# A change to a kernel

A Trainium2 kernel in raw Bass. Each change is traced through the code before it is run; then its result is given, and at the end why.

## The inputs

From the reference program:

~~~python
D_MODEL = 1024
BATCH = 1
SEQ = 256
DEPTH = 1
CHUNK = 64
D_CONV = D_MODEL
CONV_WIDTH = 31
D_SGU = D_MODEL
SGU_BLOCK = 128
SGU_GROUPS = 8
SGU_GROUP_DIM = D_SGU // SGU_GROUPS
D_IN = 2 * D_CONV + 2 * D_SGU + 2 * D_MODEL
SPLITS = (D_CONV, 2 * D_CONV, 2 * D_CONV + 2 * D_SGU, 2 * D_CONV + 2 * D_SGU + D_MODEL)
N_EXPERTS = 32
TOP_K = 4
D_EXPERT = D_MODEL
SWIGLU_LIMIT = 7.0
SWIGLU_ALPHA = 1.702
MOE_BLOCK = 128
LN_EPS = 1e-5
DEEPNORM_ALPHA = float((2 * DEPTH) ** 0.25)
DEEPNORM_BETA = float((8 * DEPTH) ** -0.25)
DEPTH_2 = 2
N_MIXERS = 2
N_POOL_LAYERS = (DEPTH_2 + 1) // 2
N_GDN_LAYERS = DEPTH_2 // 2
PLE_DIM = 256
D_FF = 4 * D_MODEL
POOL_WINDOWS = (2, 4, 8, 16)
N_POOL_GROUPS = len(POOL_WINDOWS)
POOL_GROUP = D_MODEL // N_POOL_GROUPS
GDN_HEADS = 8
GDN_HEAD_DIM = 128
GDN_KEY_DIM = GDN_HEADS * GDN_HEAD_DIM
GDN_VAL_DIM = GDN_HEADS * GDN_HEAD_DIM
GDN_CONV_DIM = 2 * GDN_KEY_DIM + GDN_VAL_DIM
CONV_WIDTH_2 = 4
RMS_EPS = 1e-6
L2_EPS = 1e-6
def setup_inputs(seed=0):
    out = dict(first_inputs(seed))
    for name, value in second_inputs(seed + 1).items():
        if name != "x":
            out[name + "_2"] = value
    return out
def setup_inputs(seed=0):
    import zlib
    import numpy as np
    out = dict(_drawn_inputs(seed))
    spreads = {}
    factors = {'b_mod': 4.473,
     'b_in': 8.0,
     'conv_b': 8.0,
     'ln_a_g': 8.0,
     'ln_a_b': 33.121,
     'b_a': 23.851,
     'ln_v_g': 8.0,
     'ln_v_b': 38.342,
     'b_s': 7.676,
     'b_b': 25.721,
     'b_out': 8.0,
     'b_router': 22.125,
     'b_gu': 8.0,
     'b_dn': 8.0,
     'post2_b': 3.048,
     'pool_b_2': 4.198,
     'gdn_norm_w_2': 25.824,
     'ple_gate_b_2': 8.0}
    for name, (base, spread) in spreads.items():
        noise = np.random.default_rng([zlib.crc32(name.encode()), seed]).standard_normal(out[name].shape)
        drawn = base * np.exp(spread * noise) if base else spread * noise
        out[name] = __import__('jax').numpy.asarray(drawn.astype(out[name].dtype))
    for name, factor in factors.items():
        out[name] = (out[name] * factor).astype(out[name].dtype)
    return out
~~~

## The kernel

This version passes the check below. Parts that the changes do not touch are left out, as marked.

~~~python
from contextlib import ExitStack
import concourse.bass as bass
from concourse import mybir
F32 = mybir.dt.float32
F32R = mybir.dt.float32r
BF16 = mybir.dt.bfloat16
I32 = mybir.dt.int32
ALU = mybir.AluOpType
ACT = mybir.ActivationFunctionType
AX = mybir.AxisListType
P = 128
BANKS = 8
BANK = 512
# ... lines 14 to 29 left out
def build(nc, A, out):
    S, D = A["x"].shape[1], A["x"].shape[2]
# ... lines 32 to 36 left out
    NE = A["w_router"].shape[2]
# ... lines 38 to 50 left out
    with ctx:
# ... lines 52 to 58 left out
        area_base = -(-nc.sbuf_base // 32) * 32
        area = sb("area", [P, 11 * 2048])
        area_r = nc.alloc_sbuf_tensor_at("area_r", [P, 11 * 2048], F32R, offset=area_base)
        apad = sb("apad", [P, ND, PADC + S])
        norm_bc = sb("norm_bc", [P, 2 * D])
        gain_bc, bias_bc = norm_bc[:, 0:D], norm_bc[:, D:2 * D]
        g2_bc = sb("g2_bc", [P, D])
        cols = sb("cols", [P, BANK])
        ident = sb("ident", [P, P])
        ones = sb("ones", [P, P])
        minus_half = sb("minus_half", [P, 8])
        before = sb("before", [P, P])
        upto = sb("upto", [P, P])
        chunk_ones = sb("chunk_ones", [P, P])
        decay_mask = sb("decay_mask", [P, P])
        level = sb("level", [P, 6, P])
        slot_row = sb("slot_row", [P, NBLK, 2, BLK])
        slot_int = g2_bc[:, 0:NBLK * 2 * BLK].bitcast(I32)
        inv_pos = sb("inv_pos", [P, 16])
        expert_hot = sb("expert_hot", [96, NE + 1], BF16)
        expert_sel = sb("expert_sel", [96, BLK], BF16)
        cond = sb("cond", [P, ND, 32])
        modc = sb("modc", [P, 48])
        sc1p = sb("sc1p", [P, ND])
        sc2p = sb("sc2p", [P, ND])
        stats = sb("stats", [P, NT, NH, 6])
        mv = sb("mv", [P, NT, 2])
        rstd = sb("rstd", [P, NT])
        w_router = sb("w_router_sb", [P, ND, NE])
        router_bc = sb("router_bc", [P, NE])
        rt = sb("rt", [P, 10, NT, NE])
        top8 = sb("top8", [P, NT, 8])
        rsum = sb("rsum", [P, NT])
        counts = sb("counts", [1, NE], I32)
        gateT = sb("gateT", [NE, S])
        place = sb("place", [P, NT, NE + 3])
        gate_of = sb("gate_of", [P, NT, NE])
        sm = sb("sm", [P, 16, NT, HEADS])
        alog_bc = sb("alog_bc", [P, HEADS])
        dt_bc = sb("dt_bc", [P, HEADS])
        normw_bc = sb("normw_bc", [P, P])
        w_ba = rt[:, 0:2, :, :].rearrange("p i t (k n) -> p (i t k) n", n=2 * HEADS)
        banks = [ctx.enter_context(nc.psum_tensor(f"bank{i}", [P, BANK], F32)) for i in range(BANKS)]
        def a(i, w=1):
            return area[:, i * 2048:(i + w) * 2048]
        def feat(i):
            return a(i).rearrange("p (m t) -> p m t", t=S)
        def tok(i):
            return a(i).rearrange("p (t d) -> p t d", d=D)
        def half(i, j):
            return area[:, i * 2048 + j * 1024:i * 2048 + (j + 1) * 1024].rearrange("p (h d) -> p h d", d=P)
        def feat_r(i):
            return area_r[:, i * 2048:(i + 1) * 2048].rearrange("p (m t) -> p m t", t=S)
        def tok_r(i):
            return area_r[:, i * 2048:(i + 1) * 2048].rearrange("p (t d) -> p t d", d=D)
        x_tok = tok(0)
        X_HIGH, X_LOW = 1, 9
        HID = 2
        HID_HIGH = (10, 7, 8, X_HIGH)
        def unit(w, kq, c):
            return w[UK * P * kq:UK * P * (kq + 1), BANK * c:BANK * (c + 1)].rearrange("(k p) n -> p k n", p=P)
        def fours(w, cs):
            return [unit(w, kq, c) for c0 in cs for kq in range(2) for c in range(c0, c0 + 4)]
        def slabs(w, cs):
            return [unit(w, kq, c) for c in cs for kq in range(w.shape[0] // (UK * P))]
        w_mod, w_in = A["w_mod"][0], A["w_in"][0]
        gdn_in, gdn_out = A["gdn_w_in_2"][0], A["gdn_w_out_2"][0]
        C = D // BANK
        stream = []
        def add(name, units):
            stream.extend((name, u) for u in units)
        mod2_halves = fours(w_mod, (4, 8))
        def add_slab(name, w, c):
            add(name, slabs(w, (c,)))
# ... lines 133 to 141 stand in the diff
        add_slab("v_1", w_in, 3 * C + 1)
        add_mod2(1)
        add_mod2(2)
        add_slab("u_0", w_in, 2 * C)
        add_mod2(3)
        add_slab("u_1", w_in, 2 * C + 1)
        add_slab("g_a_0", w_in, 4 * C)
        add_slab("g_a_1", w_in, 4 * C + 1)
        add_slab("g_b_0", w_in, 5 * C)
        add_slab("g_b_1", w_in, 5 * C + 1)
        add("w_b", slabs(A["w_b"][0], range(C)))
        add("w_a", slabs(A["w_a"][0], range(C)))
        add("w_out", slabs(A["w_out"][0], range(C)))
        PRE = len(stream)
        for i in range(2):
            if i == 1:
                add("qkv", slabs(gdn_in, range(0, 3 * C)))
                add("z", slabs(gdn_in, range(3 * C, 4 * C)))
                add("gdn_out", slabs(gdn_out, range(C)))
            add(f"gate{i}", slabs(A["ple_gate_w_2"][i], range(C)))
            add(f"w1_{i}", slabs(A["mlp_w1_2"][i], range(DFF // BANK)))
            add(f"w2_{i}", [unit(A["mlp_w2_2"][i], kq, c) for kq in range(DFF // (UK * P)) for c in range(C)])
        first_unit = {}
        for n, (name, _) in enumerate(stream):
            first_unit.setdefault(name, n)
        DN_ORDER = (0, 2, 1, 3)
        NGU, NU = ND, ND + len(DN_ORDER)
        GU_SLOTS = tuple(range(NGU))
        DN_SLOTS = ((8, 9, 10, 11), (12, 13, 14, 15))
        slot_area = [ring[:, u, :, :].rearrange("p k n -> p (k n)") for u in range(RING)] + \
                    [a(9), a(10), a(5), a(8), a(1), a(4), a(6), a(7), norm_bc[:, :]]
        ER = NU + len(DN_SLOTS[1])
        PRE_SLOTS = dict(mod1=tuple(range(8)), a_gate_0=(8, 9), a_gate_1=(0, 1), a_val_0=(2, 3), a_val_1=(0, 1),
                         v_0=(2, 3), v_1=(0, 1), u_0=(2, 3), u_1=(0, 1), g_a_0=(2, 3), g_a_1=(0, 1),
                         g_b_0=(2, 3), g_b_1=(0, 1), w_b=(2, 3, 0, 1), w_a=(4, 5, 6, 7), w_out=(8, 9, 10, 11),
# ... lines 177 to 183 stand in the diff
            for i in range(len(PRE_SLOTS[name])):
                used_at[first_unit[name] + i] = len(used_at) + 1
        for name in PRE_PARTS:
            for i in range(2):
                split_at[first_unit[name] + i] = len(split_at)
        split_unit_of = {i: n for n, i in split_at.items()}
        def pair_slots(i):
            return RING2 + 2 * (i % SPLITS), RING2 + 2 * (i % SPLITS) + 1
        pre_slot, pre_landed, pre_loads, held = {}, {}, [0] * len(slot_area), {}
        slot_freed, pair_freed = {}, {}
        for n in range(PRE):
            slot = PRE_SLOTS[stream[n][0]][n - first_unit[stream[n][0]]]
            pre_slot[n] = slot
            slot_freed[n] = held.get(slot)
            pre_loads[slot] += 1
            pre_landed[n] = 16 * pre_loads[slot]
            if n in split_at:
                i = split_at[n]
                held[slot] = ("split", i + 1)
                pair_freed[i] = [held[x] for x in pair_slots(i) if x in held]
                for x in pair_slots(i):
                    held[x] = ("used", used_at[n])
            else:
                held[slot] = ("used", used_at[n])
        def expert_slot(j, u):
            return GU_SLOTS[u] if u < NGU else DN_SLOTS[j][u - NGU]
        def expert_landed(g, j, u):
            earlier = pre_loads[expert_slot(j, u)]
            if u < NGU:
                return g * (16 * EG) + 16 * (earlier + j + 1)
            return g * 16 + 16 * (earlier + 1)
        load_order = [(0, u) for u in range(NGU)] + [(0, u) for u in range(NGU, NU)]
        for e in range(1, NE):
            load_order += [(e, u) for u in range(NGU, NU)] + [(e, u) for u in range(NGU)]
        LATE = {name: n - PRE for name, n in first_unit.items() if n >= PRE}
        def slot_of(n):
            return pre_slot[n] if n < PRE else (n - PRE) % RING2
        def landed_count(n):
            if n < PRE:
                return pre_landed[n]
            return 16 * (pre_loads[slot_of(n)] + NE + (n - PRE) // RING2 + 1)
        def unit_high(i):
            return ring_r[:, RING2 + 2 * (i % SPLITS), :, :]
        def unit_low(i):
            return ring_r[:, RING2 + 2 * (i % SPLITS) + 1, :, :]
        assert RING2 + 2 * SPLITS == RING
        def split_unit(eng, i, part):
            raw = ring[:, i % RING2, :, :]
            if part == "high":
                eng.wait_ge(w_full[i % RING2], landed_count(PRE + i))
                eng.wait_ge(w_used, PRE + NU * NE + max(i - SPLITS + 1, 0))
                nc.scalar.activation(unit_high(i), raw, ACT.Copy).then_inc(w_high, 1)
            else:
                eng.wait_ge(w_high, i + 1)
                nc.vector.tensor_tensor(unit_low(i), raw, unit_high(i), ALU.subtract).then_inc(w_split, 1)
        def split_early(eng, i, part):
            n = split_unit_of[i]
            raw = ring[:, slot_of(n), :, :]
            if part == "high":
                eng.wait_ge(w_full[slot_of(n)], landed_count(n))
                for kind, count in pair_freed[i]:
                    eng.wait_ge(w_used if kind == "used" else early_split, count)
                nc.scalar.activation(unit_high(i), raw, ACT.Copy).then_inc(early_high, 1)
            else:
                eng.wait_ge(early_high, i + 1)
                nc.vector.tensor_tensor(unit_low(i), raw, unit_high(i), ALU.subtract).then_inc(early_split, 1)
        class EarlySplitter:
            def __init__(self, eng, part):
                self.eng, self.part, self.next = eng, part, 0
            def below(self, end):
                for i in range(self.next, end):
                    split_early(self.eng, i, self.part)
                self.next = max(self.next, end)
        class Splitter:
            def __init__(self, eng, part):
                self.eng, self.part, self.next = eng, part, 0
            def below(self, end):
                for i in range(self.next, min(end, len(stream) - PRE)):
                    split_unit(self.eng, i, self.part)
                self.next = max(self.next, end)
        first_group, total = {}, [0]
        def group(name, n, align=None):
            while align is not None and total[0] % BANKS != align:
# ... lines 267 to 274 stand in the diff
        group("moe", 4, align=0)
        group("pooled", 4)
        group("pool_tok", 4)
        for i in range(2):
            if i == 1:
                group("x4T", 4)
                for s in range(6):
                    group(f"qkv{s}", 2)
                    if s:
                        group(f"qkvT{s - 1}", 2)
                group("z0", 2)
                group("ba", 1)
                group("qkvT5", 2)
                def ahead(n, *names):
                    for name, k in (("g_col", 1), ("g_row", 2), ("kT", 2), ("qT", 2), ("kbT", 2), ("AT", 2),
                                    ("qkT", 2), ("oT", 2)):
                        if name in names:
                            group(f"{name}.{n}", k)
                ahead(0, "kT", "qT")
                group("z1", 2)
                ahead(0, "g_col", "g_row", "kbT", "AT", "qkT")
                beside = {2: ("g_col", "g_row", "kT"), 3: ("qT", "kbT"), 4: ("AT",), 5: ("qkT",)}
                for n in range(NT):
                    group(f"X1.{n}", 2)
                    for s in range(1, 6):
                        group(f"T{s}.{n}", 2)
                        group(f"XX{s}.{n}", 4 if s < 5 else 2)
                        if n == 0 and s in beside:
                            ahead(1, *beside[s])
                        if n == 1 and s == 4:
                            ahead(0, "oT")
                    group(f"u.{n}", 2)
                    group(f"wT.{n}", 2)
                    for c in range(2):
                        if 2 * n + c > 0:
                            group(f"wS.{n}.{c}", 2)
                        if 2 * n + c < 3:
                            group(f"S.{n}.{c}", 2)
                        group(f"o.{n}.{c}", 2)
                group("gdn_out", 4)
                ahead(1, "oT")
            group(f"xT_{i}", 4)
            group(f"pT_{i}", 1)
            group(f"gate_{i}", 4)
            group(f"proj_{i}", 4)
            group(f"w1_{i}", 2 * DFF // BANK)
            group(f"w2_{i}", 4)
        def G(name, i=0):
            return first_group[name] + i
        def bank(g):
            return banks[g % BANKS]
        used, at = {}, [0] * BANKS
        order = []
        for name, g0 in first_group.items():
            order.append((name, g0))
        names = [n for n, _ in order]
        sizes = {}
        for j, (name, g0) in enumerate(order):
            nxt = order[j + 1][1] if j + 1 < len(order) else total[0]
            sizes[name] = nxt - g0
        sizes["gateT"] = 1
        for name in names:
            for g in range(first_group[name], first_group[name] + sizes[name]):
                at[g % BANKS] += 1
                used[g] = at[g % BANKS]
        bank_full = [sem(f"bank_full{i}") for i in range(BANKS)]
        bank_free = [sem(f"bank_free{i}") for i in range(BANKS)]
        def claim(pe, g):
            if used[g] > 1:
                pe.wait_ge(bank_free[g % BANKS], used[g] - 1)
        def full(eng, g):
            eng.wait_ge(bank_full[g % BANKS], used[g])
        def emptied(eng, g):
            eng.wait_ge(bank_free[g % BANKS], used[g])
        def fills(ins, g):
            ins.then_inc(bank_full[g % BANKS], 1)
        def empties(ins, g):
            ins.then_inc(bank_free[g % BANKS], 1)
        w_full = [sem(f"w_full{u}") for u in range(len(slot_area))]
        early_high, early_split = sem("early_high"), sem("early_split")
        h_high, h_low = sem("h_high"), sem("h_low")
        w_used = sem("w_used")
        w_high, w_split = sem("w_high"), sem("w_split")
        x_high = sem("x_high")
        alpha_done = sem("alpha_done")
        hid_high = sem("hid_high")
        root_asked, root_given = sem("root_asked"), sem("root_given")
        x_in = sem("x_in")
        packs_in = sem("packs_in")
        ws_in = sem("ws_in")
        rows_in = sem("rows_in")
        bc_in = sem("bc_in")
        bc_used = sem("bc_used")
        b_out_in = sem("b_out_in")
        b_s_in = sem("b_s_in")
        g1_ready = sem("g1_ready")
        late_in = sem("late_in")
        consts = sem("consts")
        pool_step = sem("pool_step")
        dve_step = sem("dve_step")
        act_step = sem("act_step")
        conv_step = sem("conv_step")
        mix_biased = sem("mix_biased")
        cond_ready = sem("cond_ready")
        wsT_ready = sem("wsT_ready")
        mod1_ready = sem("mod1_ready")
        hid_ready = sem("hid_ready")
        mod2_ready = sem("mod2_ready")
        xn_ready = sem("xn_ready")
        conv_ready = sem("conv_ready")
        v_ready = sem("v_ready")
        m_ready = sem("m_ready")
        route_ready = sem("route_ready")
        bgu_ready = sem("bgu_ready")
        areas_free = sem("areas_free")
        moe_pe, moe_dve, moe_act = sem("moe_pe"), sem("moe_dve"), sem("moe_act")
        diag_ready = sem("diag_ready")
        scaled = sem("scaled")
        alpha_x = sem("alpha_x")
        gate_biased = sem("gate_biased")
        ffn_in = sem("ffn_in")
        windows_ready = sem("windows_ready")
        x_ready = sem("x_ready")
        cpad_ready = sem("cpad_ready")
        silu_ready = sem("silu_ready")
        conv4_ready = sem("conv4_ready")
        gdn_dve = sem("gdn_dve")
        gdn_act = sem("gdn_act")
        u_ready = sem("u_ready")
        next_ready, g_row_exp = sem("next_ready"), sem("g_row_exp")
        pe_mark = sem("pe_mark")
        out_done = sem("out_done")
        COL, c0 = {}, 0
        for name, n in (("c", ND), ("b_mod", 48), ("b_in", 48), ("conv_b", ND), ("ln_a_g", ND), ("ln_a_b", ND),
                        ("b_a", ND), ("b_b", ND), ("b_out", ND),
                        ("gdn_conv", 3 * ND * GTAPS), ("conv_w", TAPS * ND)):
            COL[name] = c0
            c0 += n
        assert c0 <= BANK
# ... lines 414 to 416 left out
        ws_raw, wsT = half(9, 0), half(9, 1)
        mod_row = area[:, 9 * 2048:9 * 2048 + 1024].rearrange("p (r n) -> p r n", n=BANK)
        row8 = area[0:1, 10 * 2048:10 * 2048 + D]
        def col(name, i):
            return cols[:, COL[name] + i:COL[name] + i + 1]
# ... lines 422 to 495 left out
        def experts(eng, steps, overflow, last_block):
            head = {eng.engine: 0} if steps is PE else None
# ... lines 498 to 507 left out
        FIRST = [b for b in range(BANKS // 2, BANKS) if b != G("gateT") % BANKS][:2]
# ... lines 509 to 555 left out
        def _(pool):
# ... lines 557 to 620 left out
            pool.wait_ge(w_used, used_at[first_unit["mod2_3"] + 3])
# ... lines 622 to 625 left out
            for e in range(4):
                emptied(pool, G("convT", e))
                emptied(pool, G("mix", e))
# ... lines 629 to 685 left out
        def _(pe):
# ... lines 687 to 704 left out
            def feature_major(name, gname, xT, n_slab, first=0, unit0=0):
                n0 = first_unit[name] + unit0
# ... lines 707 to 721 left out
            def token_major(name, gname, lhs, n_slab, bias=None, first=0):
                n0 = first_unit[name]
                for s in range(n_slab):
                    u = [unit_ready(n0 + 2 * s), unit_ready(n0 + 2 * s + 1)]
                    for t in range(NT):
                        g = G(gname, NT * (first + s) + t)
                        claim(pe, g)
                        if bias is not None:
                            mm(bank(g)[:, :], ones[0:1, :], bias[0:1, BANK * (first + s):BANK * (first + s + 1)],
                               start=True, stop=False)
                        for k in range(ND):
                            ins = mm(bank(g)[:, :], lhs(k, t), u[k // UK][:, k % UK, :],
                                     start=k == 0 and bias is None, stop=k == ND - 1)
# ... lines 735 to 754 left out
            def feature_major_early(name, gname, xs, gi, x_half=lambda h: None):
                feature_major_parts(lambda h: early_unit(split_at[first_unit[name] + h]), gname, xs, gi, x_half)
# ... lines 757 to 759 left out
                    x_half(h)
                    u = unit_parts(h)
                    for q in range(2):
                        if h == 0:
                            claim(pe, gs[q])
                        for m in range(2):
                            c = (2 * q + m) * P
                            for k in range(UK):
                                ins = three(bank(gs[q])[:, m * S:(m + 1) * S],
                                            parts_of(u, k, slice(c, c + P)),
                                            parts_of(xs, UK * h + k, slice(None)),
                                            h == 0 and m == 0 and k == 0, h == 1 and m == 1 and k == UK - 1)
                        if h == 1:
                            fills(ins, gs[q])
                    if h == 0:
                        ins.then_inc(w_used, 1)
                    else:
                        owed[0] = True
            def token_major_late(name, gname, lhs, n_slab, bias=None):
                for s in range(n_slab):
                    for h in range(2):
                        u = late_unit(LATE[name] + 2 * s + h)
                        for t in range(NT):
                            g = G(gname, NT * s + t)
                            if h == 0:
                                claim(pe, g)
                                if bias is not None:
                                    mm(bank(g)[:, :], ones[0:1, :], bias[0:1, BANK * s:BANK * (s + 1)],
                                       start=True, stop=False)
                            for k in range(UK):
                                ins = three(bank(g)[:, :], lhs(UK * h + k, t),
                                            parts_of(u, k, slice(None)),
                                            h == 0 and k == 0 and bias is None, h == 1 and k == UK - 1)
                            if h == 1:
                                fills(ins, g)
                        if h == 0:
                            ins.then_inc(w_used, 1)
                    owed[0] = True
            xs = (feat_r(X_HIGH), feat_r(X_LOW))
            def x_parts(k, t):
                return parts_of(xs, k, slice(t * P, (t + 1) * P))
            def tokens_of(xT):
                return lambda k, t: xT[:, k, t * P:(t + 1) * P]
            def to_features(gname, src, ready, done):
                for t in range(NT):
                    pe.wait_ge(ready, done + t + 1)
                    for q in range(4):
                        g = G(gname, q)
                        if t == 0:
                            claim(pe, g)
                        for m in range(2):
                            ins = mm(bank(g)[:, m * S + t * P:m * S + (t + 1) * P],
                                     src[:, t, (2 * q + m) * P:(2 * q + m + 1) * P], ident[:, :],
                                     is_transpose=True, start=True, stop=True)
                            settle(ins)
                        if t == NT - 1:
                            fills(ins, g)
            def to_tokens(gname, src, wait=None):
                for hf in range(NH):
                    for t in range(NT):
                        if wait:
                            wait(hf)
                        transposed(G(gname, NT * hf + t),
                                   [(src[:, 4 * hf + m, t * P:(t + 1) * P], m * P) for m in range(4)])
            pe.wait_ge(consts, 1)
            pe.wait_ge(packs_in, 16 * 12)
            g = G("cols")
            claim(pe, g)
            c = 0
            for i, r in enumerate(PACK_ROWS):
                ins = mm(bank(g)[:, c:c + r], packs[0:r, i, :], ident[0:r, 0:r], is_transpose=True,
                         start=True, stop=True)
                c += r
            fills(ins, g)
            pe.wait_ge(ws_in, 16)
# ... lines 835 to 841 stand in the diff
                for k in range(UK):
                    for j in range(4):
                        ins = mm(bank(g)[32 * j:32 * j + 32, :], cond[:, UK * kq + k, :], u[j][:, k, :],
                                 start=kq == 0 and k == 0, stop=kq == 1 and k == UK - 1)
                        settle(ins)
                        if k == UK - 1 and not (kq == 1 and j == 3):
                            ins.then_inc(w_used, 1)
                if kq == 1:
                    fills(ins, g)
# ... lines 851 to 871 stand in the diff
            token_major("v_0", "v", tokens_of(hT), 1, bias=row8)
            mod2_part(2)
            token_major("v_1", "v", tokens_of(hT), 1, bias=row8, first=1)
            mod2_part(3)
            feature_major_early("u_0", "u", h_parts, 0)
            feature_major_early("u_1", "u", h_parts, 2)
            modulation_rows("mod2", 2)
            feature_major_early("g_a_0", "g_a", h_parts, 0)
            feature_major_early("g_a_1", "g_a", h_parts, 2)
            feature_major_early("g_b_0", "g_b", h_parts, 0)
            pe.wait_ge(v_ready, NT)
            pe.wait_ge(wsT_ready, 1)
            vt = tok(4)
            for q in range(4):
                g = G("mix", q)
                claim(pe, g)
                for m in range(2):
                    gr = 2 * q + m
                    for t in range(NT):
                        ins = mm(bank(g)[:, m * S + t * P:m * S + (t + 1) * P],
                                 vt[:, t, gr * P:(gr + 1) * P], wsT[:, gr, :], start=True, stop=True)
                        settle(ins)
                fills(ins, g)
            feature_major("g_b_1", "g_b", hT, 1, first=1)
            for q in range(4):
                emptied(pe, G("mix", q))
            feature_major("w_b", "w_b", feat(5), 1)
            pe.wait_ge(conv_ready, 1)
            to_tokens("convT", feat(3))
            feature_major("w_b", "w_b", feat(5), 1, first=1, unit0=2)
            to_features("yaT", tok(8), xn_ready, NT)
            for q in range(4):
                emptied(pe, G("yaT", q))
            feature_major("w_a", "w_a", feat(2), C)
            pe.wait_ge(diag_ready, 1)
            for q in range(4):
                g = G("gates_bc", q)
                claim(pe, g)
                for i in range(4):
                    ins = mm(bank(g)[:, i * P:(i + 1) * P], ones[:, :], gate_diag[:, 4 * q + i, :],
                             start=True, stop=True)
                    settle(ins)
                fills(ins, g)
            pe.wait_ge(m_ready, 4)
            token_major("w_out", "w_out", tokens_of(feat(6)), C)
            to_features("h2T", tok(3), xn_ready, 2 * NT)
            h2T = feat(1)
            pe.wait_ge(rows_in, 48)
            g = G("router")
            claim(pe, g)
            for t in range(NT):
                for k in range(ND):
                    if t == 0 and k % 2 == 0:
                        emptied(pe, G("h2T", k // 2))
                    ins = mm(bank(g)[:, t * NE:(t + 1) * NE], h2T[:, k, t * P:(t + 1) * P], w_router[:, k, :],
                             start=k == 0, stop=k == ND - 1)
            fills(ins, g)
            to_tokens("h2_tok", h2T)
            pe.wait_ge(route_ready, 2)
            g = G("pos")
            claim(pe, g)
            sel = R["sel"]
            mm(bank(g)[:, 0:NE], before[:, :], sel[:, 0, :], start=True, stop=True)
            mm(bank(g)[:, NE:2 * NE], before[:, :], sel[:, 1, :], start=True, stop=False)
            mm(bank(g)[:, NE:2 * NE], ones[:, :], sel[:, 0, :], start=False, stop=True)
            mm(bank(g)[0:1, 2 * NE:3 * NE], ones[:, 0:1], sel[:, 0, :], start=True, stop=False)
            ins = mm(bank(g)[0:1, 2 * NE:3 * NE], ones[:, 0:1], sel[:, 1, :], start=False, stop=True)
            fills(ins, g)
            pe.wait_ge(route_ready, 3)
            transposed(G("gateT"), [(gate_of[:, t, 0:NE], t * P) for t in range(NT)])
            for q in range(4):
                emptied(pe, G("h2_tok", q))
            emptied(pe, G("pos"))
            bX, bG, bU, bT = banks[4], banks[5], banks[6], banks[7]
            def step(ins):
# ... lines 947 to 1024 left out
            emptied(pe, G("gateT"))
            pe.wait_ge(route_ready, 4)
            pe.wait_ge(bgu_ready, 1)
            for i in range(4):
                t, hf = i // NH, i % NH
                ins = mm(banks[i][:, :], gateT[:, t * P:(t + 1) * P], b_dn_sb[:, hf * BANK:(hf + 1) * BANK],
# ... lines 1031 to 1323 left out
            for n_unit in range(SPLITS):
                out_part(n_unit, 0)
            o_transposed(1, lambda q: dve_step_ready())
            for q in range(2):
                emptied(pe, G("oT.1", q))
                out_part(q, 1)
            out_part(2, 1)
            out_part(3, 0)
            out_part(3, 1)
            ffn(1)
        @block.scalar
        def _(act):
            f = nc.scalar.activation
            n = [0]
            def link(ins):
                n[0] += 1
                ins.then_inc(act_step, 1)
                act.wait_ge(act_step, n[0])
            def load(dst, src, s):
                act.dma_start(dst, src).then_inc(s, 16)
            load(x_tok, A["x"][0].rearrange("(t p) d -> p t d", p=P), x_in)
            r = 0
            for v in (A["c"][0], A["b_mod"][0], A["b_in"][0], A["conv_b"][0], A["ln_a_g"][0], A["ln_a_b"][0]):
                k = v.shape[0] // P
                load(packs[r:r + k, 0, :], rows(v), packs_in)
                r += k
            r = 0
            for v in (A["b_a"][0], A["b_b"][0], A["b_out"][0]):
                load(packs[r:r + ND, 1, :], rows(v), packs_in)
                r += ND
            load(packs[0:96, 2, :], A["gdn_conv_2"][0].rearrange("j (m n) -> (j m) n", n=P), packs_in)
            cw = A["conv_w"][0].rearrange("j (m n) -> (j m) n", n=P)
            load(packs[0:P, 3, :], cw[0:P, :], packs_in)
            load(packs[0:PACK_ROWS[4], 4, :], cw[P:TAPS * ND, :], packs_in)
            load(ws_raw, A["w_s"][0].rearrange("g i j -> i g j"), ws_in)
            load(w_router[:, :, :], A["w_router"][0].rearrange("(k p) e -> p k e", p=P), rows_in)
            load(router_bc[:, :], A["b_router"][0:1, :].to_broadcast([P, NE]), rows_in)
            emptied(act, G("cols"))
            f(cond[:, :, :], cols[:, COL["c"]:COL["c"] + ND].unsqueeze(2).to_broadcast([P, ND, 32]), ACT.Silu)\
                .then_inc(cond_ready, 1)
            load(row8, A["b_in"][0:1, 3 * D:4 * D], rows_in)
            load(b_s_bc.rearrange("p g i -> p (g i)"),
                 A["b_s"][0].rearrange("(o g) i -> o (g i)", o=1).to_broadcast([P, D]), b_s_in)
            early = EarlySplitter(act, "high")
            g = G("mod1")
            full(act, g)
            empties(f(mod_row[:, 0, :], bank(g)[:, :], ACT.Copy), g)
            early.below(1)
            def pairs(gname, fn, qs=range(4)):
                for q in qs:
                    g = G(gname, q)
                    full(act, g)
                    for m in range(2):
                        ins = fn(2 * q + m, bank(g)[:, m * S:(m + 1) * S])
                    empties(ins, g)
            act.wait_ge(mod1_ready, 1)
            for q in range(4):
                g = G("hT", q)
                full(act, g)
                for m in (2 * q, 2 * q + 1):
                    ins = f(feat_r(1)[:, m, :], bank(g)[:, m % 2 * S:(m % 2 + 1) * S], ACT.Identity,
                            bias=modc[:, m:m + 1], scale=sc1p[:, m:m + 1])
                ins.then_inc(h_high, 1)
            early.below(4)
            def gate_a(m, ps):
                return f(feat(3)[:, m, :], ps, ACT.Sigmoid, bias=col("b_in", ND + m))
            def gelu_u(m, ps):
                return f(feat(5)[:, m, :], ps, ACT.Gelu, bias=col("b_in", 2 * ND + m))
            def sigmoid_a(m, ps):
                return f(feat(6)[:, m, :], ps, ACT.Sigmoid, bias=col("b_in", 4 * ND + m))
            def sigmoid_b(m, ps):
                return f(feat(7)[:, m, :], ps, ACT.Sigmoid, bias=col("b_in", 5 * ND + m))
            def gelu_v(s):
                for t in range(NT):
                    g = G("v", NT * s + t)
# ... lines 1399 to 1405 stand in the diff
            pairs("a_gate", gate_a, (0, 1))
            early.below(7)
            pairs("a_gate", gate_a, (2, 3))
            early.below(8)
            modulation_row(0)
            gelu_v(0)
            early.below(10)
            gelu_v(1)
            modulation_row(1)
            early.below(13)
            pairs("u", gelu_u, (0, 1))
            early.below(15)
            pairs("u", gelu_u, (2, 3))
            early.below(17)
            pairs("g_a", sigmoid_a, (0, 1))
            early.below(18)
            pairs("g_a", sigmoid_a, (2, 3))
            pairs("g_b", sigmoid_b)
            for hf in range(NH):
                for t in range(NT):
                    g = G("convT", NT * hf + t)
                    full(act, g)
                    empties(f(tok(8)[:, t, hf * BANK:(hf + 1) * BANK], bank(g)[:, :], ACT.Copy), g)
            pairs("yaT", lambda m, ps: f(feat(2)[:, m, :], ps, ACT.Silu, bias=col("ln_a_b", m),
                                         scale=col("ln_a_g", m)))
            for q in range(4):
                g = G("gates_bc", q)
                full(act, g)
                if q < 2:
                    for i in range(4):
                        emptied(act, G("yaT", i))
                    empties(f(g1_bc[:, q * BANK:(q + 1) * BANK], bank(g)[:, :], ACT.Copy), g)
                else:
                    empties(f(g2_bc[:, (q - 2) * BANK:(q - 1) * BANK], bank(g)[:, :], ACT.Copy), g)
            act.wait_ge(mod2_ready, 1)
            act.wait_ge(bgu_ready, 1)
            pairs("h2T", lambda m, ps: f(feat(1)[:, m, :], ps, ACT.Identity, bias=modc[:, 24 + m:25 + m],
                                         scale=sc2p[:, m:m + 1]), (0, 2))
            f(cond[:, 0, 0:1], minus_half[:, 0:1], ACT.Exp)
            act.wait_ge(route_ready, 1)
            for t in range(NT):
                ins = f(R["ex"][:, t, :], R["tmp"][:, t, :], ACT.Exp)
            ins.then_inc(moe_act, 1)
            for hf in range(NH):
                for t in range(NT):
                    g = G("h2_tok", NT * hf + t)
                    full(act, g)
                    empties(f(h2_tok[:, t, hf * BANK:(hf + 1) * BANK], bank(g)[:, :], ACT.Copy), g)
            def act_block(w, st, y):
                DV.did(act, w, "gate_min")
                f(g_sig, g_min, ACT.Sigmoid, scale=SWIGLU).then_inc(moe_act, 1)
                if isinstance(w[2], int) and w[1] == EG - 1:
                    f(xg[0], xg_staged, ACT.Copy).then_inc(moe_act, 1)
                PE.did(act, w, "spread_T")
                f(st, banks[4][:, 0:S], ACT.Copy).then_inc(moe_act, 1)
                if isinstance(w[2], int):
                    act.wait_ge(w_used, w[0] * (EG * NU) + (PRE + (w[1] + 1) * NU))
                else:
                    PE.did(act, w, "down")
                f(y, banks[7][:, :], ACT.Copy).then_inc(moe_act, 1)
            f(bgu_parts, bgu_split, ACT.Copy).then_inc(moe_act, 1)
            act.wait_ge(moe_pe, 2)
            f(xg[1], banks[FIRST[1]][:, :].rearrange("p (d s) -> p d s", s=2 * BLK), ACT.Copy).then_inc(moe_act, 1)
            act.wait_ge(route_ready, 4)
            experts(act, AC, lambda w: act_block(w, spread_T, y_blk), lambda w: act_block(w, spread_T, y_blk))
            def load_ffn(i):
                for dst, src in ((tok(7), A["ple_proj_2"][i].rearrange("(k p) n -> p k n", p=P)),
                                 (area[:, 8 * 2048:8 * 2048 + 512].rearrange("p (t c) -> p t c", t=NT),
                                  A["p_2"][i, 0].rearrange("(t p) c -> p t c", p=P)),
                                 (gate_b_bc, A["ple_gate_b_2"][i:i + 1, :].to_broadcast([P, D]))):
                    load(dst, src, ffn_in)
            late = Splitter(act, "high")
            late.below(2)
            for q in range(4):
                g = G("pooled", q)
# ... lines 1481 to 1645 left out
        def _(dve):
# ... lines 1647 to 1699 left out
            g = G("cols")
            full(dve, g)
            empties(v.tensor_copy(cols[:, 0:c0], bank(g)[:, 0:c0]), g)
            for q in range(2):
                g = G("wsT", q)
                full(dve, g)
                empties(v.tensor_copy(wsT[:, 4 * q:4 * q + 4, :],
                                      bank(g)[:, :].rearrange("p (h d) -> p h d", d=P)), g)
                emptied(dve, g)
            v.memset(wsT[KCH:P, :, 0:KCH], 0.0).then_inc(wsT_ready, 1)
# ... lines 1710 to 1712 left out
            emptied(dve, G("cols"))
            def mod_columns(g, r):
                full(dve, g)
                c = slice(16 * r, 16 * r + 16)
                empties(v.tensor_tensor(modc[:, c].rearrange("p (j i) -> p j i", i=4),
                                        bank(g)[:, :].rearrange("p (i j r) -> p j i r", i=4, r=32)[:, :, :, 0],
                                        cols[:, COL["b_mod"]:COL["b_mod"] + 48][:, c]
                                        .rearrange("p (j i) -> p j i", i=4), ALU.add), g)
                emptied(dve, g)
            mod_columns(G("mod1T"), 0)
# ... lines 1723 to 1726 left out
            for q in range(4):
                g = G("hT", q)
# ... lines 1729 to 1741 left out
            for q in range(4):
                emptied(dve, G("a_gate", q))
            acc = feat(3)
            def value_half(c):
                for q in (2 * c, 2 * c + 1):
                    g = G("a_val", q)
# ... lines 1748 to 1766 left out
            def mixed(q):
                g = G("mix", q)
# ... lines 1769 to 1778 left out
            for h in range(2 * TAPS):
# ... lines 1780 to 1786 left out
                if h == 44:
                    for r in range(2):
                        mod_columns(G("mod2T", r), 1 + r)
# ... lines 1790 to 1805 left out
            def weigh(nm, i, q):
                emptied(dve, G("g_b" if nm == "w_b" else "g_a", q))
# ... lines 1808 to 1998 left out
            g = G("gateT")
            full(dve, g)
            empties(v.tensor_copy(gateT[:, :], bank(g)[0:NE, 0:S]), g)
# ... lines 2002 to 2435 left out
~~~

## The check

Each version is built for the chip and then run in the instruction-level simulator with its race detector on. The run must end, and the outputs must be finite and agree with the reference within bounds. A version can fail by a data race, a semaphore race, a deadlock, NaN or inf, wrong values, a read of memory that it has not written, or a refusal by the build. The simulator fills memory that was never written with NaN and refuses most reads of bytes that still belong to an earlier tile.

## Change 1, to the kernel above

~~~diff
--- before.py
+++ after.py
@@ -133,9 +133,9 @@
         def add_mod2(i):
             add(f"mod2_{i}", mod2_halves[4 * i:4 * i + 4])
         add("mod1", fours(w_mod, (0,)))
+        add_mod2(0)
         add_slab("a_gate_0", w_in, C)
         add_slab("a_gate_1", w_in, C + 1)
-        add_mod2(0)
         add_slab("a_val_0", w_in, 0)
         add_slab("a_val_1", w_in, 1)
         add_slab("v_0", w_in, 3 * C)
@@ -177,7 +177,7 @@
                          mod2_0=(12, 16, 17, 18), mod2_1=(12, 16, 17, 18), mod2_2=(12, 16, 17, 18),
                          mod2_3=(12, 16, 17, 18))
         PRE_PARTS = ("a_gate_0", "a_gate_1", "a_val_0", "a_val_1", "u_0", "u_1", "g_a_0", "g_a_1", "g_b_0")
-        PE_ORDER = ("mod1", "a_gate_0", "a_gate_1", "a_val_0", "mod2_0", "a_val_1", "mod2_1", "v_0", "mod2_2", "v_1",
+        PE_ORDER = ("mod1", "mod2_0", "a_gate_0", "a_gate_1", "a_val_0", "a_val_1", "mod2_1", "v_0", "mod2_2", "v_1",
                     "mod2_3", "u_0", "u_1", "g_a_0", "g_a_1", "g_b_0", "g_b_1", "w_b", "w_a", "w_out")
         used_at, split_at = {}, {}
         for name in PE_ORDER:
@@ -267,8 +267,10 @@
                 total[0] += 1
             first_group[name] = total[0]
             total[0] += n
-        for name, n in (("cols", 1), ("wsT", 2), ("mod1", 1), ("mod1T", 1), ("hT", 4), ("a_gate", 4), ("a_val", 4),
-                        ("mod2", 2), ("v", 4), ("u", 4), ("mod2T", 2), ("g_a", 4), ("g_b", 4), ("mix", 4),
+        for name, n in (("cols", 1), ("wsT", 2), ("mod1", 1), ("mod1T", 1), ("hT", 4), ("mod2_row0", 1), ("a_gate", 4)):
+            group(name, n)
+        group("a_val", 4, align=first_group["a_gate"] % BANKS)
+        for name, n in (("mod2_row1", 1), ("v", 4), ("u", 4), ("mod2T", 2), ("g_a", 4), ("g_b", 4), ("mix", 4),
                         ("w_b", 4), ("convT", 4), ("yaT", 4), ("w_a", 4), ("gates_bc", 4), ("w_out", 4), ("h2T", 4),
                         ("router", 1), ("h2_tok", 4), ("pos", 1), ("gateT", 1)):
             group(name, n)
@@ -835,7 +837,7 @@
             for q in range(2):
                 transposed(G("wsT", q), [(ws_raw[:, 4 * q + i, :], i * P) for i in range(4)])
             def modulation_half(name, n0, r, kq):
-                g = G(name, r)
+                g = G(name) if r is None else G(f"{name}_row{r}")
                 if kq == 0:
                     claim(pe, g)
                 u = [unit_ready(n0 + j) for j in range(4)]
@@ -851,21 +853,21 @@
                     owed[0] = True
             def modulation_rows(name, rounds):
                 for r in range(rounds):
-                    emptied(pe, G(name, r))
+                    emptied(pe, G(name) if name == "mod1" else G(f"{name}_row{r}"))
                     transposed(G(name + "T", r), [(mod_row[:, r, i * P:(i + 1) * P], i * P) for i in range(4)])
             pe.wait_ge(cond_ready, 1)
-            modulation_half("mod1", first_unit["mod1"], 0, 0)
+            modulation_half("mod1", first_unit["mod1"], None, 0)
             to_features("hT", tok(2), xn_ready, 0)
-            modulation_half("mod1", first_unit["mod1"] + 4, 0, 1)
+            modulation_half("mod1", first_unit["mod1"] + 4, None, 1)
             modulation_rows("mod1", 1)
             hT = feat(8)
             h_parts = (feat_r(1), feat_r(2))
             def mod2_part(i):
                 modulation_half("mod2", first_unit[f"mod2_{i}"], i // 2, i % 2)
+            mod2_part(0)
             feature_major_early("a_gate_0", "a_gate", h_parts, 0, lambda h: pe.wait_ge(h_low, 2 + 2 * h))
             feature_major_early("a_gate_1", "a_gate", h_parts, 2)
             feature_major_early("a_val_0", "a_val", h_parts, 0)
-            mod2_part(0)
             feature_major_early("a_val_1", "a_val", h_parts, 2)
             mod2_part(1)
             pe.wait_ge(rows_in, 48)
@@ -1399,7 +1401,7 @@
                     full(act, g)
                     empties(f(tok(4)[:, t, s * BANK:(s + 1) * BANK], bank(g)[:, :], ACT.Gelu), g)
             def modulation_row(r):
-                g = G("mod2", r)
+                g = G(f"mod2_row{r}")
                 full(act, g)
                 empties(f(mod_row[:, r, :], bank(g)[:, :], ACT.Copy), g)
             early.below(5)
~~~

### Trace

**Step 1. The diff, hunk by hunk.**
- `add_mod2(0)` moves ahead of `a_gate_0`: the weight stream order, `first_unit`, and the slot history of slots 12, 16, 17, 18.
- `PE_ORDER` puts `mod2_0` second: the `used_at` counts on `w_used`.
- Group table: `mod2` (2 groups) becomes `mod2_row0` before `a_gate` and `mod2_row1` after `a_val`; `a_val` gets an `align`. This touches bank numbers and the `bank_full`/`bank_free` counts.
- `modulation_half`: the group name is derived from `r`, with `None` for `mod1`.
- `modulation_rows`: the `emptied` group names change; `mod2_part(0)` moves before `a_gate_0`.
- `modulation_row(r)` on Scalar reads `mod2_row{r}`.

**Step 2. Stream and PE order.** Do the `w_used` counts match the order in which the PE consumes units? The new calls are `mod1` half 0, `hT`, `mod1` half 1, rows, `mod2_part(0)`, `a_gate_0`, `a_gate_1`, `a_val_0`, `a_val_1`, `mod2_part(1)`, `v_0`, `mod2_part(2)`, `v_1`, `mod2_part(3)`. `PE_ORDER` lists them the same way. mod1 counts 1..8, mod2_0 9..12, a_gate_0 13..14, a_gate_1 15..16, a_val_0 17..18, a_val_1 19..20, mod2_1 21..24. They agree.

**Step 3. Slots.** `mod2_0` is first in slots 12, 16, 17, 18, and `mod2_1` still follows it there, so `slot_freed` for mod2_1 points at counts 9..12, reached before mod2_1 is needed. For `a_gate_0`, slots 8 and 9 are fresh and its pair slots were held by `mod1`, so `pair_freed` points at mod1 counts of at most 8. No cycle shows here. Whether some early tenant of those areas meets the earlier load depends on the load code, which is left out.

**Step 4. Names.** `modulation_half("mod1", ..., None, ...)` gives `G("mod1")`. `mod2_part(i)` passes `i // 2`, so 0,0,1,1 give `mod2_row0` twice and then `mod2_row1` twice. `modulation_rows("mod2", 2)` asks for both rows, and `modulation_row(r)` uses the same names. Every printed lookup exists in `first_group`.

**Step 5. Group numbers.** cols 0, wsT 1-2, mod1 3, mod1T 4, hT 5-8, mod2_row0 9, a_gate 10-13. Then `group("a_val", 4, align=first_group["a_gate"] % BANKS)` has align 10 % 8 = 2. `total` is 14 and 14 % 8 = 6, so `total[0] += 1` runs for 14, 15, 16, 17 and stops at 18 (18 % 8 = 2). So a_val is 18-21, mod2_row1 22, v 23-26, u 27-30, mod2T 31-32. Groups 14 to 17 belong to no name: nothing claims, fills or empties them.

**Step 6. Are the skipped numbers left out of the use counts?** The counting code reads `nxt = order[j + 1][1]` and `sizes[name] = nxt - g0`. For `a_gate` that is 18 - 10 = 8, not 4. The printed correction is only `sizes["gateT"] = 1`, which covers any gap before `moe` that `align=0` makes. Nothing corrects `a_gate`. So `for g in range(first_group[name], first_group[name] + sizes[name])` runs over 10..17, and `at[g % BANKS] += 1` counts 14 (bank 6), 15 (bank 7), 16 (bank 0) and 17 (bank 1) as uses.

**Step 7. Counts per bank.**
- Bank 1: wsT group 1 → 1, mod2_row0 group 9 → 2, phantom 17 → 3, v group 25 → 4.
- Bank 2: wsT 2 → 1, a_gate 10 → 2, a_val 18 → 3.
- Bank 6: hT 6 → 1, phantom 14 → 2, mod2_row1 22 → 3.
- Bank 7: hT 7 → 1, phantom 15 → 2, v 23 → 3.
- Bank 0: cols 0 → 1, hT 8 → 2, phantom 16 → 3, v 24 → 4.

**Step 8. First trips that are still sound.** `claim` for mod2_row0 waits `bank_free1 >= 1`, met by the copy of wsT group 1. Its fill makes `bank_full1` 2, which Scalar's `full` wants. a_gate 10 waits `bank_free2 >= 1`, met by wsT. a_val 18 waits `bank_free2 >= 2`, met once a_gate 10 is emptied. a_val 21 (bank 5) follows hT 5 and a_gate 13, so it waits for 2, and both drain. The PE gets through a_val and `mod2_part(1)`, which makes no claim because `kq` is 1.

**Step 9. The v groups.** `token_major("v_0", "v", ...)` at s=0, t=0 calls `claim(pe, 23)`. `used[23]` is 3, so it issues `pe.wait_ge(bank_free[7], 2)`. Increments of `bank_free7` come only through `empties` of groups on bank 7. Before this point only hT group 7 was filled, so it reaches 1. The next group on bank 7 is 23 itself. Could another engine add the missing one? `empties` follows `full`, which needs a PE fill of a bank-7 group, and the PE queue is standing at this wait. The value stays 1 for ever.

**Step 10. Remaining places.** Had group 23 gone on, group 24 (bank 0) would want `bank_free0 >= 3` against 2, and mod2_row1 `bank_free6 >= 2` against 1. Scalar stands at `gelu_v(0)` in `full(act, 23)`. `mod_row[:, 0, :]` is overwritten only after `full` of mod2_row0, whose matmuls follow the mod1T transposes in the PE queue. The Trainium skill's PSUM page states that matmuls complete in program order, so that overwrite is ordered.

**Step 11. Weighing.** The bank accounting fault is met on every schedule: four padding groups are counted as uses, and the PE waits for a release that nobody gives. An earlier load into slots 12, 16, 17 and 18 might race with an unseen tenant, but no printed line shows that, so it ranks lower. The forecast is a hang with the PE stopped at the first claim of `v`.

Verdict before the run: it deadlocks (chance of passing: 3 in 100).

### Result

The version deadlocked.

~~~text
DeadlockException: Deadlock detected!
simulate(): machine quiescent with 54 timeline(s) still parked — deadlock:
  core 0 I-103: parked on SemWait { wait: SyncWait { sync_type: semaphore, id: 139, ant_name: Some("w_used"), wait_mode: sem_ge_imm, wait_value: Some(24), wait_reg: None }, receive_overhead_ns: 0 }
  core 0 I-1211: parked on SemWait { wait: SyncWait { sync_type: semaphore, id: 139, ant_name: Some("w_used"), wait_mode: sem_ge_imm, wait_value: Some(36), wait_reg: None }, receive_overhead_ns: 8 }
  core 0 I-1896: parked on SemWait { wait: SyncWait { sync_type: semaphore, id: 115, ant_name: Some("bank_free7"), wait_mode: sem_ge_imm, wait_value: Some(2), wait_reg: None }, receive_overhead_ns: 29 }
[cut]
~~~

## Trying a fix

Steps 6, 7 and 9 already found this fault. In the message, I-1896 waits for `bank_free7` to reach 2, the claim of group 23. The two `w_used` waits, for 24 and 36, are other parked waits on units of `mod2_1` and `mod2_3`; the rest is cut.

~~~diff
--- before.py
+++ after.py
@@ -335,4 +335,5 @@
             nxt = order[j + 1][1] if j + 1 < len(order) else total[0]
             sizes[name] = nxt - g0
+        sizes["a_gate"] = 4
         sizes["gateT"] = 1
         for name in names:
~~~

With `a_gate` counted as four groups, group 23 waits for `bank_free7` at 1, group 24 for `bank_free0` at 2, and `mod2_row1` for `bank_free6` at 1; all are given. Later groups shift by four, so `gateT` moves from bank 3 to bank 7, where `FIRST` is still banks 4 and 5. The left-out expert code and the tenants of the `mod2_0` slots remain the risk, but the printed waits cover the banks, so a pass is likely. Chance of passing: 80 in 100.

The patched version passed the check.

The run confirms that `used` now counts only releases that come. The patched version was not run on a chip. The patch cures the fault and gives up nothing: the early `mod2_0` and the alignment of `a_val` stay. It corrects one name only. It moves no group number: the shift by four named above comes from the change, measured against the first kernel, and ends at `gateT`, since `moe` is aligned and starts at 80 in both. Recording `n` inside `group` would mend the size rule for any later gap as well. The run shows no conflict in the left-out expert code or in the early load's slots.

## Why change 1 failed

The deciding rule comes from the code: a claim needs one release for each earlier use that is counted on its bank, so a number that no group owns must not be counted. In the first kernel no alignment followed `a_gate`, so the next group's start gave its true size, and `sizes["gateT"] = 1` covered the gap before `moe`.

A chip would hang too (not run): the wait is in the program, and the Trainium skill's page on debugging hangs lists unsatisfiable semaphore waits as a cause.

The trace in hindsight. The trace's forecast was right. Step 6 decided it, by seeing that `a_gate` gets size 8, and step 9 names the same semaphore and value that the message prints. Step 3 rests partly on a guess: "its pair slots were held by `mod1`" needs `RING2` and `SPLITS`, whose values are not printed, and the load code is left out. The patched version keeps the early load and passes, which settles that doubt for the simulator only.

To carry over. When a change adds an alignment gap to a numbered bank rotation, check whether the code that derives group sizes from the next group's start counts the gap as uses, and recompute the first claim on each skipped bank.
